# A change to a kernel

A Trainium2 kernel in raw Bass for eight cores. Each change is traced through the code before it is run; then its result is given, and at the end why.

## The inputs

From the reference program:

~~~python
D_MODEL = 2048
BATCH = 2
SEQ = 4096
DEPTH = 1
DEC_BATCH = 8
DEC_SEQ = 64
PAST_LEN = 4096
N_HEADS = 8
HEAD_DIM = 128
ATTN_W = N_HEADS * HEAD_DIM
CONV_CH = D_MODEL - ATTN_W
CONV_WIDTH = 3
IN_COLS = 3 * ATTN_W + 3 * CONV_CH
D_FF = ((8 * D_MODEL + 3 * 256 - 1) // (3 * 256)) * 256
QBLOCK = 128
EPS = 1e-6
def setup_inputs(seed: int = 0) -> dict:
    key = jax.random.key(seed)
    ks = jax.random.split(key, 20)
    f32 = jnp.float32
    nrm = lambda k, shape, s: jax.random.normal(k, shape, f32) * s
    return {
        "x_prompt": nrm(ks[0], (BATCH, SEQ, D_MODEL), 1.0),
        "x_sample": nrm(ks[1], (DEC_BATCH, DEC_SEQ, D_MODEL), 1.0),
        "cache_k": nrm(ks[2], (DEPTH, DEC_BATCH, PAST_LEN, N_HEADS, HEAD_DIM), 1.0),
        "cache_v": nrm(ks[3], (DEPTH, DEC_BATCH, PAST_LEN, N_HEADS, HEAD_DIM), 1.0),
        "state_conv": nrm(ks[4], (DEPTH, DEC_BATCH, CONV_WIDTH - 1, CONV_CH), 1.0),
        "g_norm1": 1.0 + nrm(ks[5], (DEPTH, D_MODEL), 0.01),
        "w_in": nrm(ks[6], (DEPTH, D_MODEL, IN_COLS), D_MODEL ** -0.5),
        "g_q": 1.0 + nrm(ks[7], (DEPTH, HEAD_DIM), 0.01),
        "g_k": 1.0 + nrm(ks[8], (DEPTH, HEAD_DIM), 0.01),
        "conv_w": nrm(ks[9], (DEPTH, CONV_WIDTH, CONV_CH), CONV_WIDTH ** -0.5),
        "g_attn_out": 1.0 + nrm(ks[10], (DEPTH, ATTN_W), 0.01),
        "g_conv_out": 1.0 + nrm(ks[11], (DEPTH, CONV_CH), 0.01),
        "w_out": nrm(ks[12], (DEPTH, D_MODEL, D_MODEL), D_MODEL ** -0.5),
        "g_norm2": 1.0 + nrm(ks[13], (DEPTH, D_MODEL), 0.01),
        "w_gate": nrm(ks[14], (DEPTH, D_MODEL, D_FF), D_MODEL ** -0.5),
        "w_up": nrm(ks[15], (DEPTH, D_MODEL, D_FF), D_MODEL ** -0.5),
        "w_down": nrm(ks[16], (DEPTH, D_FF, D_MODEL), D_FF ** -0.5),
    }
~~~

## The kernel

This version passes the check below. Parts that the changes do not touch are left out, as marked.

~~~python
import contextlib
import numpy as np
import ml_dtypes
import concourse.bass as bass
import concourse.mybir as mybir
from concourse.bass_utils import run_bass_kernel_spmd
F32 = mybir.dt.float32
BF = mybir.dt.bfloat16
AF = mybir.ActivationFunctionType
ALU = mybir.AluOpType
EPS = 1e-6
NEG = -30000.0
D = 2048
DFF = 5632
NOWN = 1088
NCV = 8 * 130 + 64
class Chain:
    def __init__(self, eng, sem):
        self.eng, self.sem, self.n = eng, sem, 0
    def step(self, ins):
        self.n += 1
        ins.then_inc(self.sem, 1)
    def settle(self):
        if self.n:
            self.eng.wait_ge(self.sem, self.n)
def build():
# ... lines 27 to 44 left out
    w_in_v = d["w_in"].rearrange("(kc p) n -> p kc n", p=128)
    with contextlib.ExitStack() as es:
        uid = [0]
        def sem(name, stack=None):
            uid[0] += 1
            return (stack or es).enter_context(nc.semaphore(f"{name}_{uid[0]}"))
        def sb(name, shape, dt, stack=None):
            uid[0] += 1
            return (stack or es).enter_context(nc.sbuf_tensor(f"{name}_{uid[0]}", list(shape), dt))
        def ps(name, shape, dt, stack):
            uid[0] += 1
            return stack.enter_context(nc.psum_tensor(f"{name}_{uid[0]}", list(shape), dt))
        identb = sb("identb", [128, 128], BF); negTb = sb("negTb", [128, 128], BF); negUb = sb("negUb", [128, 128], BF)
        maskpb = sb("maskpb", [128, 256], BF); masksb = sb("masksb", [128, 1024], BF); onesb = sb("onesbs", [128, 1], BF)
        gaT = sb("gaTs", [128, 8], F32); gcT = sb("gcTs", [128, 8], F32)
        cwT = sb("cwTs", [128, 24], F32); scT = sb("scTs", [128, 16], F32)
        gqs = sb("gqs", [128, 128], F32); gkb = sb("gkb", [128, 128], F32)
        ssq_a = sb("ssq_a", [128, 9], F32); ssq_c = sb("ssq_c", [128, 9], F32)
        ra = sb("ra", [128, 9], F32); rc = sb("rc", [128, 9], F32)
        lna = sb("lna", [128, 9], F32); lnc = sb("lnc", [128, 9], F32)
        def tr(pe, out, in_):
            return pe.transpose(out=out, in_=in_, identity=identb[:in_.shape[0], :in_.shape[0]])
        s_c = sem("c0")
# ... lines 68 to 70 left out
        with nc.Block() as blk:
            @blk.sync
            def _(sp):
                for nm, t in consts:
                    sp.dma_start(out=t[:], in_=d[nm][:, :]).then_inc(s_c, 16)
                sp.wait_ge(s_c, 16 * len(consts))
            @blk.vector
            def _(dve):
                dve.wait_ge(s_c, 16 * len(consts))
                dve.tensor_scalar(out=gqs[:], in0=gqs[:], scalar1=float(128.0 ** -0.5), scalar2=None, op0=ALU.mult)
        mblocks = [(m, 128) for m in range(8)] + [(8, 64)]
# ... lines 82 to 108 stand in the diff
        hnT = [sb(f"hnT{i}", [128, 16, 128], BF, es) for i in range(2)]
        hblk = [sb(f"hblk{i}", [128, 16, 130], BF, es) for i in range(2)]
        ss = [sb(f"ss{i}", [128, 1], F32, es) for i in range(2)]
# ... lines 112 to 120 left out
        kst = [sb(f"kTst{i}", [128, 8, 256], BF, es) for i in range(2)]
        vst = [sb(f"vst{i}", [128, 8, 2, 128], BF, es) for i in range(2)]
# ... lines 123 to 127 left out
        SMP = 32
# ... lines 129 to 141 left out
        s_x = [sem("xa"), sem("xb")]
# ... lines 143 to 148 left out
        use_of, release = {}, []
# ... lines 150 to 170 left out
        with nc.Block() as blk:
            @blk.sync
            def _(sp):
# ... lines 174 to 178 left out
                def store(bi):
# ... lines 180 to 191 left out
                    if bi < SMP and i2 == 1:
                        P = bi // 2
# ... lines 194 to 306 left out
            def _(dve):
# ... lines 308 to 323 left out
                def norm_half(bi, kind, o, dst, hf, r0, r1, g):
                    i2 = bi % 2
                    use = use_of[bi, kind]
                    for h in range(4):
                        c = hf * 512 + h * 128
                        ins = dve.scalar_tensor_tensor(out=dst[r0:r1, c:c + 128], in0=pKV[use % 4][r0:r1, h * 128:(h + 1) * 128],
# ... lines 330 to 362 left out
            def _(pe):
# ... lines 364 to 383 left out
                for bi in range(NB):
# ... lines 385 to 407 left out
                    if queries(bi):
                        pe.wait_ge(s_kn, kn_of[bi, "q1"])
                        if q_of[bi] >= 1:
                            pe.wait_ge(s_qT, q_of[bi])
# ... lines 412 to 438 stand in the diff
                top = 8 * s + 7
                for P in range(top, -1, -1):
                    c0 = max(0, P // 2 - 4 * s) * 128
                    units.append(dict(seq=len(seqs), first=P == top, last=P == 0, c0=c0, P=P, h=h, s=s,
                                      mask=P // 2 >= 4 * s and P % 2 == 1))
                seqs.append((h, s))
        first_smp = len(units)
        for P in range(16, -1, -1):
            units.append(dict(seq=len(seqs), first=P == 16, last=P == 0, c0=0, P=P, h=None, s=2, mask=False))
        seqs.append((None, 2))
        NU, NS = len(units), len(seqs)
# ... lines 450 to 461 stand in the diff
                for h in range(8):
                    b = h % 2
                    if h >= 2:
                        sp.wait_ge(s_O, last_of[2 * (h - 2) + 1] + 1)
                    for hf in range(2):
                        sp.dma_start(out=kTh[b][:, hf * 2048:(hf + 1) * 2048],
# ... lines 468 to 501 stand in the diff
                    else:
                        for hh in range(8):
                            ins = pool.tensor_scalar(out=mixA[:, hh, 1024:1088], in0=o32[b][:, hh * 64:(hh + 1) * 64],
                                                     scalar1=gaT[:, hh:hh + 1], scalar2=None, op0=ALU.mult)
                        ins.then_inc(s_mx, 1)
                    pool.wait_ge(s_sq, sq + 1)
# ... lines 508 to 534 stand in the diff
                    if ui >= 2:
                        pe.wait_ge(s_E, ui - 1)
# ... lines 537 to 572 left out
                def output(ui):
# ... lines 574 to 588 left out
                    else:
                        c = c_of(P)
                        pe.wait_ge(s_cv[c % 5], 16 * (c // 5 + 1))
                        for m in range(2):
                            for hh in range(8):
# ... lines 594 to 625 stand in the diff
                        act.wait_ge(s_S, it + 1)
                        if it >= 4:
                            act.wait_ge(s_w, it - 3)
                        act.activation(out=ef[it % 4][:, 0:3:2, c0:512],
                                       in_=pS[it % 2][:, :, c0:512], func=AF.Exp).then_inc(s_E, 1)
                    if 0 <= it - 2 < NU:
                        ui = it - 2
                        c0 = units[ui]['c0']
# ... lines 634 to 636 left out
                        act.activation(out=rr[ui % 2][:, c0:512], in_=pR[:, c0:512], func=AF.Exp).then_inc(s_R, 1)
                    if 0 <= it - 1 < NU:
                        ui = it - 1
# ... lines 640 to 854 stand in the diff
                pool.memset(ssq_c[64:128, 8:9], 1.0).then_inc(s_one, 1)
                for nn in range(4):
                    if nn >= 2:
                        pool.wait_ge(s_C, (nn - 1) * NM)
                    for half in range(2):
                        pool.dma_start(out=wo[nn % 2][:, half * 8:(half + 1) * 8, :],
                                       in_=w_out_v[:, half * 8:(half + 1) * 8, nn * 512:(nn + 1) * 512]).then_inc(s_wo[nn % 2], 16)
            @blk.scalar
            def _(act):
                ch = Chain(act, s_as)
                act.wait_ge(s_one, 2)
                for src, ln, dst in ((ssq_a, lna, ra), (ssq_c, lnc, rc)):
                    ch.step(act.activation(out=ln[:, :], in_=src[:, :], func=AF.Ln, scale=1.0 / 1024, bias=EPS))
                    ch.settle()
                    act.activation(out=dst[:, :], in_=ln[:, :], func=AF.Exp, scale=-0.5).then_inc(s_r, 1)
            @blk.tensor
            def _(pe):
                for c, (nn, m, R) in enumerate(work):
# ... lines 873 to 883 left out
                    for kc in range(8):
                        ins = pe.matmul(pC[b][:R, :], lhsT=mixC[:, kc, m * 128:m * 128 + R], rhs=wo[nn % 2][:, 8 + kc, :],
                                        start=kc == 0, stop=kc == 7)
                    ins.then_inc(s_C, 1)
            @blk.vector
            def _(dve):
                dve.wait_ge(s_r, 2)
# ... lines 891 to 896 stand in the diff
                    dve.wait_ge(s_fA, c + 1)
                    dve.wait_ge(s_C, c + 1)
                    dve.scalar_tensor_tensor(out=xs, in0=pC[b][:R, :], scalar=rc[:R, m:m + 1], in1=xs, op0=ALU.mult,
                                             op1=ALU.add).then_inc(s_fC, 1)
def stage_norm(nc, d, sb, ps, sem, tr, x1, mblocks, dstT):
    with contextlib.ExitStack() as es:
# ... lines 903 to 911 left out
        with nc.Block() as blk:
            @blk.sync
            def _(sp):
                sp.dma_start(out=gb[:], in_=d["g2bc"][:, :]).then_inc(s_g, 16)
            @blk.scalar
            def _(act):
                ch = Chain(act, s_as)
# ... lines 919 to 977 left out
        for G in range(NG + 1):
# ... lines 979 to 987 left out
                def load_w(G):
                    wi = G % 2
                    if G >= 2:
                        pool.wait_ge(s_up, (G - 1) * NGU)
                    pool.dma_start(out=wg[wi][:, :, :], in_=wgv[:, :, G * GW:(G + 1) * GW]).then_inc(s_wg[wi], 16)
                    pool.dma_start(out=wu[wi][:, :, :], in_=wuv[:, :, G * GW:(G + 1) * GW]).then_inc(s_wu[wi], 16)
# ... lines 994 to 1066 left out
            def _(sp):
                for m, R in mblocks:
                    sp.wait_ge(s_x, (NG - 1) * NDN + 4 * m + 4)
                    if m < 8:
                        sp.dma_start(out=d["y_p"][m * 128:(m + 1) * 128, :], in_=x1[:, m, :]).then_inc(s_y, 16)
                    else:
                        sp.dma_start(out=d["y_s"][:, :], in_=x1[:64, m, :]).then_inc(s_y, 16)
                sp.wait_ge(s_y, 16 * len(mblocks))
# ... lines 1075 to 1102 left out
        gaT=np.ascontiguousarray(f(g_attn_out)[0].reshape(8, 128).T),
        gcT=np.ascontiguousarray(f(g_conv_out)[0].reshape(8, 128).T),
        cwT=np.ascontiguousarray(f(conv_w)[0].reshape(3, 8, 128).transpose(2, 1, 0).reshape(128, 24)),
# ... lines 1106 to 1118 left out
    R = res.results
# ... lines 1120 to 1134 left out
~~~

## The check

Each version is built for the chip and then run in the instruction-level simulator with its race detector on. The run must end, and the outputs must be finite and agree with the reference within bounds. A version can fail by a data race, a semaphore race, a deadlock, NaN or inf, wrong values, a read of memory that it has not written, or a refusal by the build. The simulator fills memory that was never written with NaN and refuses most reads of bytes that still belong to an earlier tile. The race detector takes semaphore waits and drains, with what follows from them, as order. Queue order serves between TensorE's matmuls and transposes, except in the row-tile case below; on another engine it does not order a compute instruction's write after an earlier compute instruction's read, whatever the distance. It also counts as data races, when nothing orders them, two engines on one PSUM bank and 32-partition quadrant, reads included; two matmuls from different row tiles of one tiling mode into one bank and quadrant; and two Pool instructions in which different Q7 cores both read or both write the same 16 partitions, the cores being counted from each operand's start partition. A wait on an engine's compute instruction covers its earlier compute instructions. Most reads of SBUF or PSUM bytes last written under another tensor's name are refused, padding included.

## Change 1, to the kernel above

~~~diff
--- before.py
+++ after.py
@@ -82,27 +82,26 @@
         tiles = [(0, 512), (512, 512), (1024, 64)]
         with contextlib.ExitStack() as esM:
             mixA = sb("mixA", [128, 8, NOWN], BF, esM)
+            mixC = sb("mixC", [128, 8, NOWN], BF, esM)
             with contextlib.ExitStack() as esQ:
                 qT = sb("qTc", [128, 8, NOWN], BF, esQ)
                 knew = sb("knew", [128, 8, 128], BF, esQ)
                 vnew = sb("vnew", [128, 1024], BF, esQ)
-                stage_a(nc, d, sb, ps, sem, tr, w_in_v, mixA, qT, knew, vnew, gqs, gkb)
-                stage_attn(nc, d, sb, ps, sem, tr, qT, knew, vnew, identb, negTb, negUb, maskpb, masksb, onesb, gaT,
-                           mixA, ssq_a)
+                stage_a(nc, d, sb, ps, sem, tr, w_in_v, mixA, mixC, qT, knew, vnew, gqs, gkb)
+                stage_mix(nc, d, sb, ps, sem, tr, w_in_v, qT, knew, vnew, identb, negTb, negUb, maskpb, masksb, onesb, gaT,
+                          mixA, ssq_a, mixC, cwT, scT, gcT, ssq_c)
             with contextlib.ExitStack() as esC:
                 x1 = sb("x1", [128, 9, D], F32, esC)
-                with contextlib.ExitStack() as esC12:
-                    mixC = sb("mixC", [128, 8, NOWN], BF, esC12)
-                    stage_conv(nc, d, sb, ps, sem, w_in_v, mixC, x1, cwT, scT, gcT, onesb, ssq_c)
-                    stage_out(nc, d, sb, ps, sem, mblocks, mixA, mixC, x1, ssq_a, ssq_c, lna, lnc, ra, rc)
+                stage_out(nc, d, sb, ps, sem, mblocks, mixA, mixC, x1, ssq_a, ssq_c, lna, lnc, ra, rc)
                 h2T = sb("h2T", [128, 16, NOWN], BF, esC)
                 stage_norm(nc, d, sb, ps, sem, tr, x1, mblocks, h2T)
                 stage_ffn(nc, d, sb, ps, sem, tiles, mblocks, h2T, x1)
     return nc
-def stage_a(nc, d, sb, ps, sem, tr, w_in_v, spare, qT, knew, vnew, gqs, gkb):
+def stage_a(nc, d, sb, ps, sem, tr, w_in_v, spare0, spare1, qT, knew, vnew, gqs, gkb):
     with contextlib.ExitStack() as es:
-        w = [sb(f"wA{i}", [128, 16, 512], BF, es) for i in range(5)]
-        w.append(spare[:, :, :].rearrange("p a b -> p (a b)")[:, 0:8192].rearrange("p (k n) -> p k n", n=512))
+        w = [sb(f"wA{i}", [128, 16, 512], BF, es) for i in range(4)]
+        for t in (spare0, spare1):
+            w.append(t[:, :, :].rearrange("p a b -> p (a b)")[:, 0:8192].rearrange("p (k n) -> p k n", n=512))
         g1b = sb("g1b", [128, D], F32, es)
         xb = [sb(f"xb{i}", [128, D], F32, es) for i in range(2)]
         hn = [sb(f"hn{i}", [128, D], BF, es) for i in range(2)]
@@ -412,27 +411,37 @@
                         for h in range(8):
                             ins = tr(pe, pQT[:, h, :R], qbf[:R, h * 128:(h + 1) * 128])
                         ins.then_inc(s_trq, 1)
-def stage_attn(nc, d, sb, ps, sem, tr, qT, knew, vnew, identb, negTb, negUb, maskpb, masksb, onesb, gaT, mixA, ssq_a):
+def stage_mix(nc, d, sb, ps, sem, tr, w_in_v, qT, knew, vnew, identb, negTb, negUb, maskpb, masksb, onesb, gaT,
+              mixA, ssq_a, mixC, cwT, scT, gcT, ssq_c):
     with contextlib.ExitStack() as es:
         kTh = [sb(f"kTh{i}", [128, 4096], BF, es) for i in range(2)]
         Vh = [sb(f"Vh{i}", [128, 16, 256], BF, es) for i in range(2)]
         kst = [sb(f"kstc{i}", [128, 2, 1024], BF, es) for i in range(2)]
-        vst = [sb(f"vstc{i}", [128, 2, 1024], BF, es) for i in range(5)]
-        kTs = [sb(f"kTs{i}", [128, 16, 128], BF, es) for i in range(2)]
+        hTo = sb("hTo", [128, 16, NCV], BF, es)
+        flat = hTo[:, :, :].rearrange("p k t -> p (k t)")
+        vst = [flat[:, i * 2048:(i + 1) * 2048].rearrange("p (m n) -> p m n", m=2) for i in range(5)]
+        kTs = [flat[:, (5 + i) * 2048:(6 + i) * 2048].rearrange("p (a b) -> p a b", b=128) for i in range(2)]
+        wc = [sb(f"wc{i}", [128, 3, 16, 128], BF, es) for i in range(2)]
+        c32 = sb("c32", [128, 390], F32, es)
+        u32 = [sb(f"u32{i}", [128, 390], F32, es) for i in range(2)]
+        t1 = sb("t1", [128, 384], F32, es)
+        oc32 = [sb(f"oc32{i}", [128, 384], F32, es) for i in range(2)]
+        osqc = sb("osqc", [128, 384], F32, es)
+        cacc = sb("cacc", [128, NOWN], F32, es)
+        cpT = sb("cpT", [128, 16], F32, es); csT = sb("csT", [128, 16], F32, es)
         ef = [sb(f"ef{i}", [128, 3, 512], BF, es) for i in range(4)]
         tt = [sb(f"tt{i}", [128, 512], BF, es) for i in range(2)]
         lg = [sb(f"lg{i}", [128, 512], BF, es) for i in range(2)]
         rr = [sb(f"rr{i}", [128, 512], BF, es) for i in range(2)]
         wt = [sb(f"wt{i}", [128, 2, 512], BF, es) for i in range(3)]
         o32 = [sb(f"o32{i}", [128, 512], F32, es) for i in range(2)]
-        osq = [sb(f"osq{i}", [128, 512], F32, es) for i in range(2)]
-        oacc = sb("oacc", [128, 1152], F32, es)
-        osum = sb("osum", [128, 512], F32, es)
-        oh = sb("oh", [128, 1152], BF, es); ol = sb("ol", [128, 1152], BF, es)
+        osq = sb("osq", [128, 512], F32, es)
+        oacc = sb("oacc", [128, NOWN], F32, es)
         pS = [ps(f"pS{i}", [128, 2, 512], F32, es) for i in range(2)]
         pR = ps("pR", [128, 512], F32, es)
         pO = ps("pO", [128, 512], F32, es)
-        pC = ps("pC", [128, 16, 128], BF, es)
+        pX = [ps(f"pX{i}", [128, 512], F32, es) for i in range(2)]
+        pC = [t[:, :].bitcast(BF).rearrange("p (a b) -> p a b", b=128) for t in pX]
         units, seqs = [], []
         for h in range(8):
             for s in range(2):
@@ -450,12 +459,35 @@
         last_of = {u['seq']: ui for ui, u in enumerate(units) if u['last']}
         def c_of(P):
             return 15 - P
+        tiles = [(0, 390), (390, 390), (780, 324)]
+        work = [(g, ti) for g in range(8) for ti in range(3)]
+        order = (1, 2, 0)
+        fill, n = [0] * (NU + 3), 0
+        for it in range(first_smp):
+            if units[it]['h'] >= 1:
+                fill[it] = {0: 8, 128: 7, 256: 6, 384: 4}[units[it]['c0']]
+            if it == first_smp - 1:
+                fill[it] = 1152 - n
+            n += fill[it]
+        done, n = [], 0
+        for it in range(first_smp):
+            n += fill[it]
+            while len(done) < n // 16:
+                done.append(it)
+        at_u = [done[3 * c + 1] + 1 for c in range(24)]
+        at_o = [max(at_u[c] + 3, done[3 * c + 2] + 1) for c in range(24)]
         s_kvl = [[sem("kva0"), sem("kva1")], [sem("kvb0"), sem("kvb1")]]
         s_ck = [sem("ck0"), sem("ck1")]; s_cv = [sem(f"cv{i}") for i in range(5)]
         s_C = sem("C"); s_kTs = [sem("kTsA"), sem("kTsD")]
         s_S = sem("S"); s_E = sem("E"); s_f = sem("f"); s_T = sem("T"); s_L = sem("L"); s_tri = sem("tri"); s_R = sem("R")
         s_w = sem("w"); s_O = sem("O"); s_oc = sem("oc"); s_mx = sem("mx"); s_sq = sem("sq"); s_sum = sem("sum")
         s_hi = sem("hi"); s_M = sem("M"); s_ps = sem("ps")
+        s_h = [sem(f"hl{i}") for i in range(3)]; s_wc = [sem("wc0"), sem("wc1")]; s_G = sem("G"); s_c = sem("c32")
+        s_u = sem("u"); s_co = sem("co"); s_csq = sem("csq"); s_csum = sem("csum"); s_cs = sem("cs")
+        s_out = sem("cvo"); s_ds = sem("dsc")
+        release = []
+        for c in range(24):
+            release += [(s_c, c + 1), (s_u, c + 1), (s_co, c + 1)]
         with nc.Block() as blk:
             @blk.sync
             def _(sp):
@@ -468,34 +500,59 @@
                                      in_=d["k_keep"][h, :, hf * 2048:(hf + 1) * 2048]).then_inc(s_kvl[hf][b], 16)
                         sp.dma_start(out=Vh[b][:, hf * 8:(hf + 1) * 8, :],
                                      in_=d["v_keep"][h, :, hf * 8:(hf + 1) * 8, :]).then_inc(s_kvl[hf][b], 16)
+                    if h == 0:
+                        for ti, (T0, n) in enumerate(tiles):
+                            sp.dma_start(out=hTo[:, :, T0:T0 + n], in_=d["h_keep"][:, :, T0:T0 + n]).then_inc(s_h[ti], 16)
+                sp.wait_ge(s_cs, 16)
+                sp.dma_start(out=d["conv_pT"][:, :], in_=cpT[:, :]).then_inc(s_out, 16)
+                sp.dma_start(out=d["conv_sT"][:, :], in_=csT[:, :]).then_inc(s_out, 16)
+                sp.wait_ge(s_out, 32)
             @blk.gpsimd
             def _(pool):
                 ckv = d["ck"].rearrange("(P p m) n -> P p m n", p=128, m=2)
                 cvv = d["cv"].rearrange("(P p m) n -> P p m n", p=128, m=2)
-                def load_cache(P):
-                    c = c_of(P)
+                def load_keys(c):
                     if c >= 2:
                         pool.wait_ge(s_C, c - 1)
-                    pool.dma_start(out=kst[c % 2][:, :, :], in_=ckv[P]).then_inc(s_ck[c % 2], 16)
+                    pool.dma_start(out=kst[c % 2][:, :, :], in_=ckv[15 - c]).then_inc(s_ck[c % 2], 16)
+                def load_values(c):
                     if c >= 5:
                         pool.wait_ge(s_O, first_smp + c - 3)
-                    pool.dma_start(out=vst[c % 5][:, :, :], in_=cvv[P]).then_inc(s_cv[c % 5], 16)
-                load_cache(15)
-                load_cache(14)
-                load_cache(13)
-                pool.memset(oacc[:, 1088:1152], 0.0).then_inc(s_ps, 1)
-                for sq, (h, s) in enumerate(seqs):
+                    else:
+                        pool.wait_ge(s_G, 72)
+                    pool.dma_start(out=vst[c % 5][:, :, :], in_=cvv[15 - c]).then_inc(s_cv[c % 5], 16)
+                def load_w(g):
+                    if g >= 2:
+                        pool.wait_ge(s_G, 9 * (g - 1))
+                    for j in order:
+                        c0 = 3072 + 1024 * j + g * 128
+                        pool.dma_start(out=wc[g % 2][:, j, :, :], in_=w_in_v[:, :, c0:c0 + 128]).then_inc(s_wc[g % 2], 16)
+                def conv_out(c):
+                    g, ti = work[c]
+                    b = c % 2
+                    n = 384 if ti < 2 else 320
+                    pool.wait_ge(s_co, c + 1)
+                    if ti == 2:
+                        pool.tensor_copy(out=cpT[:, 2 * g:2 * g + 2], in_=u32[b][:, 258:260]).then_inc(s_cs, 1)
+                        pool.tensor_copy(out=csT[:, 2 * g:2 * g + 2], in_=u32[b][:, 324:326]).then_inc(s_cs, 1)
+                    if c >= 1:
+                        pool.wait_ge(s_csum, c)
+                    pool.tensor_scalar(out=mixC[:, g, ti * 384:ti * 384 + n], in0=oc32[b][:, :n], scalar1=gcT[:, g:g + 1], scalar2=None,
+                                       op0=ALU.mult)
+                    pool.tensor_tensor(out=osqc[:, :n], in0=oc32[b][:, :n], in1=oc32[b][:, :n], op=ALU.mult).then_inc(s_csq, 1)
+                    pool.wait_ge(s_csq, c + 1)
+                    acc = cacc[:, ti * 384:ti * 384 + n]
+                    if g == 0:
+                        pool.tensor_copy(out=acc, in_=osqc[:, :n]).then_inc(s_csum, 1)
+                    else:
+                        pool.tensor_tensor(out=acc, in0=acc, in1=osqc[:, :n], op=ALU.add).then_inc(s_csum, 1)
+                def attn_out(sq):
+                    h, s = seqs[sq]
                     b = sq % 2
-                    if sq == NS - 2:
-                        load_cache(12)
-                        load_cache(11)
-                    if sq == NS - 1:
-                        for P in range(10, -1, -1):
-                            load_cache(P)
                     pool.wait_ge(s_oc, sq + 1)
-                    if sq >= 2:
-                        pool.wait_ge(s_sum, sq - 1)
-                    pool.tensor_tensor(out=osq[b][:, :], in0=o32[b][:, :], in1=o32[b][:, :], op=ALU.mult).then_inc(s_sq, 1)
+                    if sq >= 1:
+                        pool.wait_ge(s_sum, sq)
+                    pool.tensor_tensor(out=osq[:, :], in0=o32[b][:, :], in1=o32[b][:, :], op=ALU.mult).then_inc(s_sq, 1)
                     if h is not None:
                         pool.tensor_scalar(out=mixA[:, h, s * 512:(s + 1) * 512], in0=o32[b][:, :], scalar1=gaT[:, h:h + 1],
                                            scalar2=None, op0=ALU.mult).then_inc(s_mx, 1)
@@ -508,27 +565,51 @@
                     if h is not None:
                         acc = oacc[:, s * 512:(s + 1) * 512]
                         if h == 0:
-                            pool.tensor_copy(out=acc, in_=osq[b][:, :]).then_inc(s_sum, 1)
+                            pool.tensor_copy(out=acc, in_=osq[:, :]).then_inc(s_sum, 1)
                         else:
-                            pool.wait_ge(s_sum, sq - 1)
-                            pool.tensor_tensor(out=acc, in0=acc, in1=osq[b][:, :], op=ALU.add).then_inc(s_sum, 1)
-                    else:
-                        pool.tensor_tensor(out=osum[:, 0:256], in0=osq[b][:, 0:256], in1=osq[b][:, 256:512], op=ALU.add).then_inc(s_ps, 1)
+                            pool.tensor_tensor(out=acc, in0=acc, in1=osq[:, :], op=ALU.add).then_inc(s_sum, 1)
+                    else:
+                        pool.tensor_tensor(out=osq[:, 0:256], in0=osq[:, 0:256], in1=osq[:, 256:512], op=ALU.add).then_inc(s_ps, 1)
+                        pool.wait_ge(s_ps, 1)
+                        pool.tensor_tensor(out=osq[:, 0:128], in0=osq[:, 0:128], in1=osq[:, 128:256], op=ALU.add).then_inc(s_ps, 1)
                         pool.wait_ge(s_ps, 2)
-                        pool.tensor_tensor(out=osum[:, 256:384], in0=osum[:, 0:128], in1=osum[:, 128:256], op=ALU.add).then_inc(s_ps, 1)
-                        pool.wait_ge(s_ps, 3)
-                        pool.tensor_tensor(out=oacc[:, 1024:1088], in0=osum[:, 256:320], in1=osum[:, 320:384], op=ALU.add).then_inc(s_sum, 1)
+                        pool.tensor_tensor(out=oacc[:, 1024:1088], in0=osq[:, 0:64], in1=osq[:, 64:128], op=ALU.add).then_inc(s_sum, 1)
+                load_w(0)
+                load_w(1)
+                for it in range(NU + 3):
+                    for c in range(24):
+                        if at_o[c] + 1 == it:
+                            conv_out(c)
+                    for g in range(2, 8):
+                        if done[9 * (g - 1) - 1] + 1 == it:
+                            load_w(g)
+                    if it == first_smp - 24:
+                        load_keys(0)
+                        load_keys(1)
+                    if it == first_smp:
+                        for c in range(5):
+                            load_values(c)
+                    if first_smp < it <= first_smp + 16:
+                        c = it - first_smp - 1
+                        if 2 <= c + 2 < 16:
+                            load_keys(c + 2)
+                        if 5 <= c < 16:
+                            load_values(c)
+                    if it >= 3 and units[it - 3]['last']:
+                        attn_out(units[it - 3]['seq'])
             @blk.tensor
             def _(pe):
                 def cache_keys(P):
                     c = c_of(P)
                     pe.wait_ge(s_ck[c % 2], 16 * (c // 2 + 1))
+                    if c == 0:
+                        pe.wait_ge(s_co, 24)
                     if c >= 1:
                         pe.wait_ge(s_kTs[0], c)
                         pe.wait_ge(s_kTs[1], c)
                     for h in range(8):
                         for m in range(2):
-                            ins = tr(pe, pC[:, 2 * h + m, :], kst[c % 2][:, m, h * 128:(h + 1) * 128])
+                            ins = tr(pe, pC[h // 4][:, 2 * (h % 4) + m, :], kst[c % 2][:, m, h * 128:(h + 1) * 128])
                     ins.then_inc(s_C, 1)
                 def scores(ui):
                     u = units[ui]; b = ui % 2; c0 = u['c0']; h = u['h']; P = u['P']
@@ -594,32 +675,55 @@
                                 ins = pe.matmul(pO[:, hh * 64:(hh + 1) * 64], lhsT=vst[c % 5][:, m, hh * 128:(hh + 1) * 128],
                                                 rhs=w[:, m, hh * 64:(hh + 1) * 64], start=False, stop=u['last'] and m == 1 and hh == 7)
                     ins.then_inc(s_O, 1)
-                cache_keys(15)
+                n_cv = [0]
+                def conv(count):
+                    for _ in range(count):
+                        k, kc = divmod(n_cv[0], 16)
+                        n_cv[0] += 1
+                        c, k3 = divmod(k, 3)
+                        g, ti = work[c]
+                        T0, n = tiles[ti]
+                        if kc == 0:
+                            if ti == 0 and k3 == 0:
+                                pe.wait_ge(s_wc[g % 2], 48 * (g // 2 + 1))
+                            if g == 0 and k3 == 0:
+                                pe.wait_ge(s_h[ti], 16)
+                            if k >= 2:
+                                pe.wait_ge(*release[k - 2])
+                        ins = pe.matmul(pX[k % 2][:, :n], lhsT=wc[g % 2][:, order[k3], kc, :], rhs=hTo[:, kc, T0:T0 + n],
+                                        start=kc == 0, stop=kc == 15)
+                        if kc == 15:
+                            ins.then_inc(s_G, 1)
                 scores(0)
                 for it in range(NU + 3):
                     if it + 1 < NU:
                         scores(it + 1)
-                        if it + 1 >= first_smp and 0 <= units[it + 1]['P'] - 1 < 15:
-                            cache_keys(units[it + 1]['P'] - 1)
-                    if 0 <= it - 3 < NU:
+                    if it - 3 >= 0:
                         output(it - 3)
+                    conv(fill[it] // 2)
+                    if it + 1 < NU and it + 1 >= first_smp and units[it + 1]['P'] >= 1:
+                        cache_keys(units[it + 1]['P'] - 1)
                     if 0 <= it - 2 < NU:
                         rest(it - 2)
+                    conv(fill[it] - fill[it] // 2)
                     if 0 <= it - 1 < NU:
                         triangle(it - 1)
-                pe.wait_ge(s_hi, 2)
-                for m in range(9):
-                    pe.matmul(pO[:, m:m + 1], lhsT=oh[:, m * 128:(m + 1) * 128], rhs=onesb[:, :], start=m == 0, stop=False)
-                    ins = pe.matmul(pO[:, m:m + 1], lhsT=ol[:, m * 128:(m + 1) * 128], rhs=onesb[:, :], start=False, stop=m == 8)
-                ins.then_inc(s_M, 1)
+                pe.wait_ge(s_hi, 4)
+                for acc, hi, lo in ((pO, ef[0], ef[1]), (pR, ef[2], ef[3])):
+                    hi = hi[:, :, :].rearrange("p a b -> p (a b)")
+                    lo = lo[:, :, :].rearrange("p a b -> p (a b)")
+                    for m in range(9):
+                        R = 128 if m < 8 else 64
+                        pe.matmul(acc[:R, m:m + 1], lhsT=hi[:, m * 128:m * 128 + R], rhs=onesb[:, :], start=m == 0, stop=False)
+                        ins = pe.matmul(acc[:R, m:m + 1], lhsT=lo[:, m * 128:m * 128 + R], rhs=onesb[:, :], start=False, stop=m == 8)
+                    ins.then_inc(s_M, 1)
             @blk.scalar
             def _(act):
                 def move_cache(c):
                     act.wait_ge(s_C, c + 1)
                     if c >= 2:
                         act.wait_ge(s_S, first_smp + c)
-                    act.activation(out=kTs[c % 2][:, 0:8, :], in_=pC[:, 0:8, :], func=AF.Copy).then_inc(s_kTs[0], 1)
-                move_cache(0)
+                    act.activation(out=kTs[c % 2][:, 0:8, :], in_=pC[0][:, :, :], func=AF.Copy).then_inc(s_kTs[0], 1)
                 for it in range(NU + 2):
                     if it < NU:
                         u = units[it]; c0 = u['c0']
@@ -640,215 +744,133 @@
                         c0 = units[ui]['c0']
                         act.wait_ge(s_T, ui + 1)
                         act.activation(out=lg[ui % 2][:, c0:512], in_=tt[ui % 2][:, c0:512], func=AF.Ln, bias=1.0).then_inc(s_L, 1)
-                    if it + 1 < NU and it + 1 >= first_smp and 0 <= units[it + 1]['P'] - 1 < 15:
+                    for c in range(24):
+                        if done[3 * c] == it:
+                            n = tiles[work[c][1]][1]
+                            act.wait_ge(s_G, 3 * c + 1)
+                            if c >= 1:
+                                act.wait_ge(s_u, c)
+                            act.activation(out=c32[:, :n], in_=pX[(3 * c) % 2][:, :n], func=AF.Copy).then_inc(s_c, 1)
+                    if it + 1 < NU and it + 1 >= first_smp and units[it + 1]['P'] >= 1:
                         move_cache(c_of(units[it + 1]['P'] - 1))
             @blk.vector
             def _(dve):
+                ch = Chain(dve, s_ds)
                 def move_cache(c):
                     dve.wait_ge(s_C, c + 1)
                     if c >= 2:
                         dve.wait_ge(s_S, first_smp + c)
-                    dve.tensor_copy(out=kTs[c % 2][:, 8:16, :], in_=pC[:, 8:16, :]).then_inc(s_kTs[1], 1)
-                move_cache(0)
+                    dve.tensor_copy(out=kTs[c % 2][:, 8:16, :], in_=pC[1][:, :, :]).then_inc(s_kTs[1], 1)
+                def blocks_of(c):
+                    u = u32[c % 2]
+                    if work[c][1] < 2:
+                        return [(u[:, 0:390].rearrange("p (b t) -> p b t", t=130), t1[:, 0:384].rearrange("p (b t) -> p b t", t=128), 128)]
+                    return [(u[:, 0:260].rearrange("p (b t) -> p b t", t=130), t1[:, 0:256].rearrange("p (b t) -> p b t", t=128), 128),
+                            (u[:, 260:326].rearrange("p (b t) -> p b t", t=66), t1[:, 256:320].rearrange("p (b t) -> p b t", t=64), 64)]
+                def conv_u(c):
+                    g, ti = work[c]
+                    u, ph = u32[c % 2], pX[(3 * c + 1) % 2]
+                    dve.wait_ge(s_c, c + 1)
+                    dve.wait_ge(s_G, 3 * c + 2)
+                    if c >= 3:
+                        dve.wait_ge(s_cs, 2 * (c // 3))
+                    if ti < 2:
+                        dve.tensor_tensor(out=u[:, :390], in0=ph[:, :390], in1=c32[:, :390], op=ALU.mult).then_inc(s_u, 1)
+                    else:
+                        dve.tensor_tensor(out=u[:, 0:260], in0=ph[:, 0:260], in1=c32[:, 0:260], op=ALU.mult)
+                        dve.tensor_copy(out=u[:, 260:262], in_=scT[:, 2 * g:2 * g + 2])
+                        dve.tensor_tensor(out=u[:, 262:326], in0=ph[:, 260:324], in1=c32[:, 260:324], op=ALU.mult).then_inc(s_u, 1)
+                def conv_tap(c, tap):
+                    g, ti = work[c]
+                    w = cwT[:, 3 * g + tap:3 * g + tap + 1]
+                    if tap == 2:
+                        dve.wait_ge(s_u, c + 1)
+                    ch.settle()
+                    for U, T, n in blocks_of(c):
+                        if tap == 2:
+                            ch.step(dve.tensor_scalar(out=T, in0=U[:, :, 2:2 + n], scalar1=w, scalar2=None, op0=ALU.mult))
+                        else:
+                            ch.step(dve.scalar_tensor_tensor(out=T, in0=U[:, :, tap:tap + n], scalar=w, in1=T, op0=ALU.mult, op1=ALU.add))
+                def conv_gate(c):
+                    g, ti = work[c]
+                    o, pb = oc32[c % 2], pX[(3 * c + 2) % 2]
+                    T = blocks_of(c)[0][1]
+                    dve.wait_ge(s_G, 3 * c + 3)
+                    if c >= 2:
+                        dve.wait_ge(s_csq, c - 1)
+                    ch.settle()
+                    if ti < 2:
+                        dve.tensor_tensor(out=o[:, 0:384].rearrange("p (b t) -> p b t", t=128),
+                                          in0=pb[:, 0:390].rearrange("p (b t) -> p b t", t=130)[:, :, 2:130], in1=T,
+                                          op=ALU.mult).then_inc(s_co, 1)
+                    else:
+                        dve.tensor_tensor(out=o[:, 0:256].rearrange("p (b t) -> p b t", t=128),
+                                          in0=pb[:, 0:260].rearrange("p (b t) -> p b t", t=130)[:, :, 2:130], in1=T, op=ALU.mult)
+                        dve.tensor_tensor(out=o[:, 256:320], in0=pb[:, 260:324], in1=t1[:, 256:320], op=ALU.mult).then_inc(s_co, 1)
                 for it in range(NU + 3):
-                    if 0 <= it - 1 < NU:
-                        ui = it - 1
-                        c0 = units[ui]['c0']
-                        e = ef[ui % 4]
-                        dve.wait_ge(s_E, ui + 1)
+                    if it < NU:
+                        c0 = units[it]['c0']
+                        e = ef[it % 4]
+                        dve.wait_ge(s_E, it + 1)
                         dve.scalar_tensor_tensor(out=e[:, 1, c0:512], in0=e[:, 0, c0:512], scalar=1.0, in1=e[:, 2, c0:512],
                                                  op0=ALU.add, op1=ALU.mult).then_inc(s_f, 1)
-                        dve.wait_ge(s_f, ui + 1)
-                        if ui >= 2:
-                            dve.wait_ge(s_L, ui - 1)
-                        dve.tensor_tensor(out=tt[ui % 2][:, c0:512], in0=e[:, 0, c0:512], in1=e[:, 1, c0:512], op=ALU.add).then_inc(s_T, 1)
-                    if it + 1 < NU and it + 1 >= first_smp and 0 <= units[it + 1]['P'] - 1 < 15:
-                        move_cache(c_of(units[it + 1]['P'] - 1))
+                        dve.wait_ge(s_f, it + 1)
+                        if it >= 2:
+                            dve.wait_ge(s_L, it - 1)
+                        dve.tensor_tensor(out=tt[it % 2][:, c0:512], in0=e[:, 0, c0:512], in1=e[:, 1, c0:512], op=ALU.add).then_inc(s_T, 1)
                     if 0 <= it - 2 < NU:
                         ui = it - 2
-                        u = units[ui]
-                        c0 = u['c0']
+                        c0 = units[ui]['c0']
                         n = 512 - c0
                         dve.wait_ge(s_R, ui + 1)
                         if ui >= 3:
                             dve.wait_ge(s_O, ui - 2)
                         dve.tensor_tensor(out=wt[ui % 3][:, :, c0:512], in0=ef[ui % 4][:, 0:2, c0:512],
                                           in1=rr[ui % 2][:, c0:512].unsqueeze(1).to_broadcast([128, 2, n]), op=ALU.mult).then_inc(s_w, 1)
-                    if 0 <= it - 3 < NU and units[it - 3]['last']:
+                    if it >= 3 and units[it - 3]['last']:
                         sq = units[it - 3]['seq']
                         dve.wait_ge(s_O, it - 2)
                         if sq >= 2:
                             dve.wait_ge(s_mx, sq - 1)
                         dve.tensor_copy(out=o32[sq % 2][:, :], in_=pO[:, :]).then_inc(s_oc, 1)
+                    for c in range(24):
+                        if it == at_u[c]:
+                            conv_u(c)
+                        if at_u[c] < it <= at_u[c] + 3:
+                            conv_tap(c, 2 - (it - at_u[c] - 1))
+                        if it == at_o[c]:
+                            conv_gate(c)
+                    if it + 1 < NU and it + 1 >= first_smp and units[it + 1]['P'] >= 1:
+                        move_cache(c_of(units[it + 1]['P'] - 1))
                 dve.wait_ge(s_sum, NS)
-                dve.wait_ge(s_ps, 1)
-                dve.tensor_copy(out=oh[:, :], in_=oacc[:, :]).then_inc(s_hi, 1)
-                dve.wait_ge(s_hi, 1)
-                dve.tensor_tensor(out=ol[:, :], in0=oacc[:, :], in1=oh[:, :], op=ALU.subtract).then_inc(s_hi, 1)
-                dve.wait_ge(s_M, 1)
-                dve.tensor_copy(out=ssq_a[:, :], in_=pO[:, 0:9])
-def stage_conv(nc, d, sb, ps, sem, w_in_v, mixC, x1, cwT, scT, gcT, onesb, ssq_c):
-    with contextlib.ExitStack() as es:
-        NP = 6
-        hTo = sb("hTo", [128, 16, NCV], BF, es)
-        wc = [sb(f"wc{i}", [128, 3, 16, 128], BF, es) for i in range(2)]
-        c32 = [sb(f"c32{i}", [128, 390], F32, es) for i in range(2)]
-        u32 = [sb(f"u32{i}", [128, 390], F32, es) for i in range(2)]
-        t1 = [sb(f"t1{i}", [128, 384], F32, es) for i in range(2)]
-        oc32 = [sb(f"oc32{i}", [128, 384], F32, es) for i in range(2)]
-        osq = [sb(f"osqc{i}", [128, 384], F32, es) for i in range(2)]
-        cacc = sb("cacc", [128, 1152], F32, es)
-        ch_ = sb("chi", [128, 1152], BF, es); cl_ = sb("clo", [128, 1152], BF, es)
-        cpT = sb("cpT", [128, 16], F32, es); csT = sb("csT", [128, 16], F32, es)
-        pG = [ps(f"pG{i}", [128, 512], F32, es) for i in range(NP)]
-        pQ = ps("pQ", [128, 16], F32, es)
-        s_h = [sem(f"hl{i}") for i in range(3)]; s_x = sem("xl")
-        s_wc = [sem("wc0"), sem("wc1")]; s_G = sem("G"); s_c = sem("c32"); s_u = sem("u"); s_us = sem("us"); s_oc = sem("oc")
-        s_sq = sem("sq"); s_sum = sem("sum"); s_cs = sem("cs"); s_out = sem("cvo"); s_ds = sem("dsc")
-        s_hi = sem("hic"); s_Q = sem("Q"); s_z = sem("zc")
-        tiles = [(0, 390), (390, 390), (780, 324)]
-        work = [(g, ti) for g in range(8) for ti in range(3)]
-        order = (1, 2, 0)
-        release = []
-        for c in range(24):
-            release += [(s_c, c + 1), (s_u, c + 1), (s_oc, c + 1)]
-        with nc.Block() as blk:
-            @blk.sync
-            def _(sp):
-                for ti, (T0, n) in enumerate(tiles):
-                    sp.dma_start(out=hTo[:, :, T0:T0 + n], in_=d["h_keep"][:, :, T0:T0 + n]).then_inc(s_h[ti], 16)
-                for m in range(8):
-                    sp.dma_start(out=x1[:, m, :], in_=d["x_own"][m * 128:(m + 1) * 128, :]).then_inc(s_x, 16)
-                sp.dma_start(out=x1[:64, 8, :], in_=d["x_smp"][:, :]).then_inc(s_x, 16)
-                sp.wait_ge(s_x, 16 * 9)
-                sp.wait_ge(s_cs, 16)
-                sp.dma_start(out=d["conv_pT"][:, :], in_=cpT[:, :]).then_inc(s_out, 16)
-                sp.dma_start(out=d["conv_sT"][:, :], in_=csT[:, :]).then_inc(s_out, 16)
-                sp.wait_ge(s_out, 32)
-            @blk.tensor
-            def _(pe):
-                for c, (g, ti) in enumerate(work):
-                    T0, n = tiles[ti]
-                    for k3, j in enumerate(order):
-                        k = 3 * c + k3
-                        if ti == 0 and k3 == 0:
-                            pe.wait_ge(s_wc[g % 2], 48 * (g // 2 + 1))
-                        if g == 0 and k3 == 0:
-                            pe.wait_ge(s_h[ti], 16)
-                        if k >= NP:
-                            pe.wait_ge(*release[k - NP])
-                        for kc in range(16):
-                            ins = pe.matmul(pG[k % NP][:, :n], lhsT=wc[g % 2][:, j, kc, :], rhs=hTo[:, kc, T0:T0 + n],
-                                            start=kc == 0, stop=kc == 15)
-                        ins.then_inc(s_G, 1)
-                pe.wait_ge(s_hi, 2)
-                for m in range(9):
-                    pe.matmul(pQ[:, m:m + 1], lhsT=ch_[:, m * 128:(m + 1) * 128], rhs=onesb[:, :], start=m == 0, stop=False)
-                    ins = pe.matmul(pQ[:, m:m + 1], lhsT=cl_[:, m * 128:(m + 1) * 128], rhs=onesb[:, :], start=False, stop=m == 8)
-                ins.then_inc(s_Q, 1)
-            @blk.scalar
-            def _(act):
-                for c, (g, ti) in enumerate(work):
-                    T0, n = tiles[ti]
-                    act.wait_ge(s_G, 3 * c + 1)
-                    if c >= 2:
-                        act.wait_ge(s_u, c - 1)
-                    act.activation(out=c32[c % 2][:, :n], in_=pG[(3 * c) % NP][:, :n], func=AF.Copy).then_inc(s_c, 1)
-            @blk.vector
-            def _(dve):
-                ch = Chain(dve, s_ds)
-                n_cs = 0
-                for c, (g, ti) in enumerate(work):
-                    T0, n = tiles[ti]
-                    b = c % 2
-                    u, t, o, cc = u32[b], t1[b], oc32[b], c32[b]
-                    ph, pb = pG[(3 * c + 1) % NP], pG[(3 * c + 2) % NP]
-                    dve.wait_ge(s_c, c + 1)
-                    dve.wait_ge(s_G, 3 * c + 2)
-                    if n_cs:
-                        dve.wait_ge(s_cs, n_cs)
-                    if ti < 2:
-                        dve.tensor_tensor(out=u[:, :390], in0=ph[:, :390], in1=cc[:, :390], op=ALU.mult).then_inc(s_u, 1)
-                        parts = [(u[:, 0:390].rearrange("p (b t) -> p b t", t=130), t[:, 0:384].rearrange("p (b t) -> p b t", t=128), 128)]
-                    else:
-                        dve.tensor_tensor(out=u[:, 0:260], in0=ph[:, 0:260], in1=cc[:, 0:260], op=ALU.mult)
-                        dve.tensor_copy(out=u[:, 260:262], in_=scT[:, 2 * g:2 * g + 2]).then_inc(s_us, 1)
-                        dve.tensor_tensor(out=u[:, 262:326], in0=ph[:, 260:324], in1=cc[:, 260:324], op=ALU.mult).then_inc(s_u, 1)
-                        parts = [(u[:, 0:260].rearrange("p (b t) -> p b t", t=130), t[:, 0:256].rearrange("p (b t) -> p b t", t=128), 128),
-                                 (u[:, 260:326].rearrange("p (b t) -> p b t", t=66), t[:, 256:320].rearrange("p (b t) -> p b t", t=64), 64)]
-                        n_cs += 2
-                    dve.wait_ge(s_u, c + 1)
-                    for U, T, w in parts:
-                        ch.step(dve.tensor_scalar(out=T, in0=U[:, :, 2:2 + w], scalar1=cwT[:, 3 * g + 2:3 * g + 3], scalar2=None,
-                                                  op0=ALU.mult))
-                    ch.settle()
-                    for tap in (1, 0):
-                        for U, T, w in parts:
-                            ch.step(dve.scalar_tensor_tensor(out=T, in0=U[:, :, tap:tap + w], scalar=cwT[:, 3 * g + tap:3 * g + tap + 1],
-                                                             in1=T, op0=ALU.mult, op1=ALU.add))
-                        ch.settle()
-                    dve.wait_ge(s_G, 3 * c + 3)
-                    if c >= 2:
-                        dve.wait_ge(s_sq, c - 1)
-                    if ti < 2:
-                        dve.tensor_tensor(out=o[:, 0:384].rearrange("p (b t) -> p b t", t=128),
-                                          in0=pb[:, 0:390].rearrange("p (b t) -> p b t", t=130)[:, :, 2:130], in1=parts[0][1],
-                                          op=ALU.mult).then_inc(s_oc, 1)
-                    else:
-                        dve.tensor_tensor(out=o[:, 0:256].rearrange("p (b t) -> p b t", t=128),
-                                          in0=pb[:, 0:260].rearrange("p (b t) -> p b t", t=130)[:, :, 2:130], in1=parts[0][1],
-                                          op=ALU.mult)
-                        dve.tensor_tensor(out=o[:, 256:320], in0=pb[:, 260:324], in1=t[:, 256:320], op=ALU.mult).then_inc(s_oc, 1)
-                dve.wait_ge(s_sum, 24)
-                dve.wait_ge(s_z, 1)
-                dve.tensor_copy(out=ch_[:, :], in_=cacc[:, :]).then_inc(s_hi, 1)
-                dve.wait_ge(s_hi, 1)
-                dve.tensor_tensor(out=cl_[:, :], in0=cacc[:, :], in1=ch_[:, :], op=ALU.subtract).then_inc(s_hi, 1)
-                dve.wait_ge(s_Q, 1)
-                dve.tensor_copy(out=ssq_c[:, :], in_=pQ[:, 0:9])
-            @blk.gpsimd
-            def _(pool):
-                def load_w(g):
-                    if g >= 2:
-                        pool.wait_ge(s_G, 9 * (g - 1))
-                    for j in order:
-                        c0 = 3072 + 1024 * j + g * 128
-                        pool.dma_start(out=wc[g % 2][:, j, :, :], in_=w_in_v[:, :, c0:c0 + 128]).then_inc(s_wc[g % 2], 16)
-                load_w(0)
-                load_w(1)
-                pool.memset(cacc[:, 1088:1152], 0.0).then_inc(s_z, 1)
-                for c, (g, ti) in enumerate(work):
-                    b = c % 2
-                    if ti == 0 and 1 <= g < 7:
-                        load_w(g + 1)
-                    n = 384 if ti < 2 else 320
-                    pool.wait_ge(s_oc, c + 1)
-                    if ti == 2:
-                        pool.tensor_copy(out=cpT[:, 2 * g:2 * g + 2], in_=u32[b][:, 258:260]).then_inc(s_cs, 1)
-                        pool.tensor_copy(out=csT[:, 2 * g:2 * g + 2], in_=u32[b][:, 324:326]).then_inc(s_cs, 1)
-                    if c >= 2:
-                        pool.wait_ge(s_sum, c - 1)
-                    pool.tensor_scalar(out=mixC[:, g, ti * 384:ti * 384 + n], in0=oc32[b][:, :n], scalar1=gcT[:, g:g + 1], scalar2=None,
-                                       op0=ALU.mult)
-                    pool.tensor_tensor(out=osq[b][:, :n], in0=oc32[b][:, :n], in1=oc32[b][:, :n], op=ALU.mult).then_inc(s_sq, 1)
-                    pool.wait_ge(s_sq, c + 1)
-                    acc = cacc[:, ti * 384:ti * 384 + n]
-                    if g == 0:
-                        pool.tensor_copy(out=acc, in_=osq[b][:, :n]).then_inc(s_sum, 1)
-                    else:
-                        pool.wait_ge(s_sum, c - 2)
-                        pool.tensor_tensor(out=acc, in0=acc, in1=osq[b][:, :n], op=ALU.add).then_inc(s_sum, 1)
+                dve.wait_ge(s_csum, 24)
+                for i, (acc, hi, lo) in enumerate(((oacc, ef[0], ef[1]), (cacc, ef[2], ef[3]))):
+                    hi = hi[:, :, :].rearrange("p a b -> p (a b)")
+                    lo = lo[:, :, :].rearrange("p a b -> p (a b)")
+                    dve.tensor_copy(out=hi[:, 0:NOWN], in_=acc[:, :]).then_inc(s_hi, 1)
+                    dve.wait_ge(s_hi, 2 * i + 1)
+                    dve.tensor_tensor(out=lo[:, 0:NOWN], in0=acc[:, :], in1=hi[:, 0:NOWN], op=ALU.subtract).then_inc(s_hi, 1)
+                dve.wait_ge(s_M, 2)
+                for acc, ssq in ((pO, ssq_a), (pR, ssq_c)):
+                    dve.tensor_copy(out=ssq[:, 0:8], in_=acc[:, 0:8])
+                    dve.tensor_copy(out=ssq[:64, 8:9], in_=acc[:64, 8:9])
 def stage_out(nc, d, sb, ps, sem, mblocks, mixA, mixC, x1, ssq_a, ssq_c, lna, lnc, ra, rc):
     with contextlib.ExitStack() as es:
         wo = [sb(f"wo{i}", [128, 16, 512], BF, es) for i in range(2)]
         pA = [ps(f"pA{i}", [128, 512], F32, es) for i in range(2)]
         pC = [ps(f"pC{i}", [128, 512], F32, es) for i in range(2)]
         w_out_v = d["w_out"].rearrange("(kc p) n -> p kc n", p=128)
+        s_x = [sem(f"xl{i}") for i in range(9)]
         s_one = sem("one"); s_wo = [sem("wo0"), sem("wo1")]; s_as = sem("aso"); s_r = sem("r"); s_A = sem("A"); s_C = sem("C")
         s_fA = sem("fA"); s_fC = sem("fC")
         NM = len(mblocks)
         work = [(nn, m, R) for nn in range(4) for m, R in mblocks]
         with nc.Block() as blk:
+            @blk.sync
+            def _(sp):
+                for m, R in mblocks:
+                    src = d["x_own"][m * 128:(m + 1) * 128, :] if m < 8 else d["x_smp"][:, :]
+                    sp.dma_start(out=x1[:R, m, :], in_=src).then_inc(s_x[m], 16)
             @blk.gpsimd
             def _(pool):
                 pool.memset(ssq_a[64:128, 8:9], 1.0).then_inc(s_one, 1)
@@ -891,6 +913,8 @@
                 for c, (nn, m, R) in enumerate(work):
                     b = c % 2
                     xs = x1[:R, m, nn * 512:(nn + 1) * 512]
+                    if nn == 0:
+                        dve.wait_ge(s_x[m], 16)
                     dve.wait_ge(s_A, c + 1)
                     dve.scalar_tensor_tensor(out=xs, in0=pA[b][:R, :], scalar=ra[:R, m:m + 1], in1=xs, op0=ALU.mult,
                                              op1=ALU.add).then_inc(s_fA, 1)
~~~

### Trace

1. The diff, hunk by hunk.
 - build: mixC moves up beside mixA; stage_attn and stage_conv become stage_mix; x1 is allocated afterwards.
 - stage_a: four wA buffers plus two views, on mixA and mixC.
 - stage_mix allocations: hTo; vst and kTs as views of hTo; wc, c32, u32, t1, oc32, osqc, cacc; a single osq; pX in place of pC, with pC a bitcast of pX.
 - Schedule: fill, done, at_u, at_o, release; new semaphores.
 - sync: h_keep loads, conv outputs. gpsimd: loads, conv_out, attn_out by `it`.
 - tensor: conv filler, cache_keys position, final sums into pO and pR through ef. scalar: c32 copies. vector: conv_u, conv_tap, conv_gate, split rows for ssq.
 - stage_out: x1 loads with s_x[m].

2. PSUM banks: pS 2x2, pR 1, pO 1, pX 2 make 8, the whole 16 KiB.

3. SBUF in stage_mix, bytes per partition. Outside: mixA and mixC 17408 each, qT 17408, knew 2048, vnew 2048 make 56320. Constants: 256x3 + 512 + 2048 + 2, small ones 32+32+96+64+512+512+36x6, about 4.8 KB. Stage: kTh 16384, Vh 16384, kst 8192, hTo 16x1104x2 = 35328, wc 24576, c32 1560, u32 3120, t1 1536, oc32 3072, osqc 1536, cacc 4352, cpT and csT 128, ef 12288, tt, lg and rr 6144, wt 6144, o32 4096, osq 2048, oacc 4352 make 151240. Sum 56320 + 4800 + 151240 = 212360, against about 208 KiB. This is within 5 KiB, so exactly: constants 768+512+2048+2+32+32+96+64+512+512+216 = 4794. Stage additions: 16384+16384=32768; +8192=40960; +35328=76288; +24576=100864; +1560=102424; +3120=105544; +1536=107080; +3072=110152; +1536=111688; +4352=116040; +128=116168; +12288=128456; +6144=134600; +6144=140744; +4096=144840; +2048=146888; +4352=151240. Total 212354, with about 500 bytes left. Padding to 32 bytes for about eleven small tensors adds under 300. NCV = 1104 and five vst plus two kTs need 14336 of 17664 elements. It fits, if usable space is the 208 KiB that the Trainium skill's SBUF page gives approximately.

4. stage_a space: one wA (16384) goes, mixC (17408) is added: +1024 bytes. The w list still has six entries. The total cannot be formed; growth is small. Views end at 8192 of 8704 elements.

5. Counts of fill. Per h, s=0 has P 7..0: c0 = 384,384,256,256,128,128,0,0, fills 4,4,6,6,7,7,8,8 = 50. s=1 has P 15..0: P 15..8 give 50; P 7..0 give c0 = 0, 64. So 114 per pair of a head; `max(0, P//2-4s)` agrees. Heads 1..7 give 798. The last is forced: 1152 - 790 = 362 at first_smp-1. NU = 24x8 + 17 = 209, first_smp = 192. So about 350 matmuls (22 groups) sit in the last slot, it=191. done has 72 entries, all at most 191. Does this deadlock?

6. At it=191, n before = 790: 49 groups done before (784 matmuls). Groups 49..71 have done=191. For c=16: groups 48,49,50; done[48] = 190 or earlier, done[49]=191. c=17..23 have all done=191, so at_u=192, at_o=195. PE at it=191 runs conv(181), then rest(189), then conv(181). Group k waits release[k-2]. Group 51 (c=17,k3=0) waits release[49] = s_u 17, conv_u(16) at it=192 on DVE. PE at it=191 has issued scores(192) and output(188), but rest(189) stands between the halves, and triangle(190) after. DVE reaches at_u[16]=192 only after its it=191 and the attention part of it=192: for it=192 s_E >= 193, then wt for ui=190, s_R >= 191, which needs PE rest(190). PE issues rest(190) at it=192, after conv at it=191 ends. Conv at it=191 first half covers matmuls 790..970, groups up to 60. Group 51 at it=191 waits for s_u 17, which needs DVE at it=192, which needs PE's rest(190). That would be a cycle, provided fill is as computed.

7. Check of the sum. fill's condition `units[it]['h'] >= 1` for h=1..7 : 7 heads. s=0 top=7, P 7..0; s=1 top=15, c0 = max(0, P//2-4)*128. P=15: 7-4=3 → 384; 14 → 384; 13,12 → 256; 11,10 → 128; 9,8 → 0; 7..0 → 0. For s=0: P=7: 3 → 384; 6 → 384; 5,4 → 256; 3,2 → 128; 1,0 → 0. Fills: {0:8,128:7,256:6,384:4}. s=0: 4+4+6+6+7+7+8+8 = 50. s=1: 50 + 8x8 = 114. Step 5 mistook 114 for the pair; it is s=1 alone. Per head 164; seven heads 1148; less the last 8 gives 1140, and the last fill is 12. So step 6's cycle falls away.

8. Redo the end. n before 191 is 1140, 71 groups done (1136) before; group 71 at 191. Cross check of waits: group k's matmuls run about two slots long; 16 matmuls at 8 per slot. Group k=3c+2 waits s_c c+1 (c32 copy at done[3c]); group 3c+3 waits s_u c+1 (at_u = done[3c+1]+1); group 3c+4 waits s_co c+1 (at_o >= at_u+3).

9. Is the s_u wait early enough? With 8 per slot aligned, groups end at slots t, t+2, t+4. Let done[3c+1] = d. Group 3c+2 starts in slot d or d+1 and ends at d+2; group 3c+3 starts at d+2 or d+3. DVE's conv_u at it=d+1 follows wt of ui=d-1, needing rest(d-1) at PE slot d+1, before the second half of that slot. Group 3c+3 starting at slot d+2 follows, closed. For s_co: at_o = max(d+4, done[3c+2]+1). Group 3c+4 starts when group 3c+3 ends, about d+4. DVE at it=d+4 first does wt(d+2), needing rest(d+2) at PE slot d+4, between the halves.

10. Does group 3c+4 ever begin in the first half of slot d+4, or earlier?
 Group 3c+1's last matmul lies in slot d; groups 3c+2 and 3c+3 take 32 more, so 3c+4 begins 33 after it. From that last matmul in slot d at offset r remaining in the slot (r = 0..7), slots d+1..d+3 supply at most 24, so 3c+4 starts at 33 > 24 + r = at most 31: never earlier than d+4. In slot d+4 its index is 33-24-r = 9-r: for r=0 or 1 it is 9 or 8; r=5 gives index 4, in the first half (fill//2 = 4). So r >= 5 with all-8 slots would put its start in the first half.

11. Phase in the all-8 stretches: is r=5..7 reachable? Totals: each head adds 164 = 4 mod 16. Cumulative in head 1: 4,8,14,20,27,34,42,50; then s=1: 54,58,64,70,77,84,92,100, then 108..164. Group ends at multiples of 16. In the run 92→100: 96 is 4 in, r=4; group 6 ends there. Then 112 at 108..116, r=4. Ends at 112,128,144,160 are r=4; index 9-4 = 5, the second half. Head h starts at 164(h-1), so offset mod 8 changes by 4: in the odd heads residue of the run 92+8i mod 8 = 4, r=4; in even heads 256 mod 8 = 0, r=0. Both reach the second half at worst.

12. Runs broken by shorter slots delay the start: r up to 7 needs slots d+1..d+4 with sizes summing. The start falls in the first half of slot d+4 only if r + sum(d+1..d+3) >= 29; with the sum at most 24 that needs r >= 5. The group end with r >= 5 followed by three slots of 8: the slot d followed by 8,8,8. Candidates are slot boundaries before: head 1 s=0's final 42 and 50 are followed by 4. s=1: slot 92 (7 in, 84..92? order 77,84 are the 7s, 92,100 the 8s). The end slot before three 8s is 77→84 or later; r>=5 at 84 needs a multiple of 16 in 78,79: 80 gives r=4. Other heads shift by 164: boundary residue 84+164k mod 16 = 4,8,12,0 cycling; r equals that residue if at most 6: r=4 only, or 0 (ends exactly). Closed: a sum of 23 (7, 8, 8 after the slot 70→77) needs r >= 6, and the boundary 77+164k mod 16 = 13,1,5,9 gives r at most 5. The s_u analogue: group 3c+3 begins 17 after; slots d+1 gives at most 8, so r+8 < 17 unless r = 9: never in d+1, closed. s_c: ACT's copy at it=done[3c], after exp(it), rest-dependent steps of it-2 and s_T; group 3c+2 starts 17 after, beyond that slot. ACT at it needs S(it+1) and s_R source of it-2: earlier than d+1's end.

13. The at_o branch done[3c+2]+1: if slots are short, at_o follows group 3c+2 by a slot. Group 3c+4 starts 17 after the end d2 of 3c+2, at d2+2 or later; DVE's d2+1 needs PE's rest(d2-1) in slot d2+1. Closed.

14. Order among conv steps on DVE. at_u spacing for consecutive c is 48 matmuls, at least 6 slots, so taps do not overlap; t1 tap 2 of c+1 follows gate c. t1 rewritten after the gate read: tap 2 waits s_u c+2, from conv_u(c+1) on the same engine after gate c, which covers earlier instructions. u32 reuse: conv_u(c) writes u32[c%2], read by taps of c-2; the conv_tap settles of c-2 do not cover its own last tap 0 reads, but gate(c-2) settles: DVE's ch.settle in gate waits taps' completion, closed. Pool reads cpT from u32: s_cs 2*(c//3), for c=4 (buffer 0, after c=2): 2, closed.

15. oc32: gate c waits s_csq c-1, covering Pool's tensor_scalar and square. c32: ACT waits s_u c. s_c and s_u then order pX. DVE reads pX by gate 3c+2; PE's group 3c+4 waits s_co.

16. Pool waits. conv_out(c) at at_o+1 <= 192+4; load_values at first_smp=192 waits s_G 72. hTo overwritten at vst 0..4 only after all matmuls; kTs at 10240..14336 is written by ACT/DVE after s_C, which PE orders after the conv. cache_keys(15) is at it=191, before the second conv half? It stands between conv(6) and conv(6) at it+1=192: P=16, so cache_keys(15) fires at it=191, after conv(fill//2), with `wait_ge(s_co, 24)`.

17. Is group 71 complete by then? At it=191 fill is 12: conv(6) leaves 6 matmuls of group 71 (1140+6=1146 of 1152). Then cache_keys(15), since `it + 1 >= first_smp` holds at 192 and units[192]['P']=16. It waits s_co 24. s_co 24 comes from conv_gate(23), waiting `dve.wait_ge(s_G, 72)`. s_G 72 is PE's last matmul, issued later on the same queue.

18. Does first_smp start one later? `first_smp = len(units)` after the heads, unit 192 has P=16, h None. At it=191, units[192]['P']-1 = 15, c=0, so `if c == 0: pe.wait_ge(s_co, 24)` executes with six matmuls still queued behind it. PE waits in order; conv_gate(23) is also placed at at_o >= 192. The cycle is PE → DVE gate → s_G 72 → PE.

19. Recheck of the position: the loop reads `conv(fill[it] // 2)`, `if it + 1 < NU ...: cache_keys`, `rest(it - 2)`, `conv(fill[it] - fill[it] // 2)`. The queue order is as stated. Even the P=16 unit cannot avoid it: `units[it + 1]['P'] >= 1` is true.

20. Weighed: space is tight but adds up, and the group release waits close. The wait of step 18 is certain on every schedule, since fill[191] is 12 and half remains. The forecast is a deadlock.

Verdict before the run: it deadlocks (chance of passing: 4 in 100).

### Result

The version deadlocked.

~~~text
DeadlockException: Deadlock detected!
simulate(): machine quiescent with 5 timeline(s) still parked — deadlock:
  Core 0: PE waits for DVE, DVE waits for PE.
  Core 0: PE is stuck at I-9835 (EventSemaphore, just before kernel.py:66): co_179 (Sem171) is 23 and must be >= 24. DVE I-14656 (TensorTensor, kernel.py:809) would add 1, but comes 48 instructions after I-14608, where DVE is stuck.
  Core 0: DVE is stuck at I-14608 (EventSemaphore, just before kernel.py:763): C_152 (Sem144) is 0 and must be >= 1. PE I-9851 (Matmult, kernel.py:66) would add 1, but comes 16 instructions after I-9835, where PE is stuck; 15 more instructions would add to it.
  Core 0: PL is stuck at I-6412 (EventSemaphore, just before kernel.py:523): G_176 (Sem168) is 71 and must be >= 72. PE I-9859 (Matmult, kernel.py:693) would add 1, but comes 24 instructions after I-9835, where PE is stuck.
  Core 0: ACT is stuck at I-12461 (EventSemaphore, just before kernel.py:726): C_152 (Sem144) is 0 and must be >= 1. PE I-9851 (Matmult, kernel.py:66) would add 1, but comes 16 instructions after I-9835, where PE is stuck; 15 more instructions would add to it.
  Core 0: SP is stuck at I-6134 (EventSemaphore, just before kernel.py:507): cs_182 (Sem174) is 14 and must be >= 16. PL I-6433 (TensorCopy, kernel.py:536) would add 1, but comes 21 instructions after I-6412, where PL is stuck; 1 more instruction would add to it.
~~~

## Why change 1 failed

Another version passed the same check. Against the failing version:

~~~diff
--- before.py
+++ after.py
@@ -463,10 +463,10 @@
         work = [(g, ti) for g in range(8) for ti in range(3)]
         order = (1, 2, 0)
         fill, n = [0] * (NU + 3), 0
-        for it in range(first_smp):
-            if units[it]['h'] >= 1:
-                fill[it] = {0: 8, 128: 7, 256: 6, 384: 4}[units[it]['c0']]
-            if it == first_smp - 1:
+        for it in range(first_smp - 6):
+            if it >= 18:
+                fill[it] = min({0: 8, 128: 7, 256: 6, 384: 4}[units[it]['c0']], 1152 - n)
+            if it == first_smp - 7:
                 fill[it] = 1152 - n
             n += fill[it]
         done, n = [], 0
@@ -714,8 +714,8 @@
                     lo = lo[:, :, :].rearrange("p a b -> p (a b)")
                     for m in range(9):
                         R = 128 if m < 8 else 64
-                        pe.matmul(acc[:R, m:m + 1], lhsT=hi[:, m * 128:m * 128 + R], rhs=onesb[:, :], start=m == 0, stop=False)
-                        ins = pe.matmul(acc[:R, m:m + 1], lhsT=lo[:, m * 128:m * 128 + R], rhs=onesb[:, :], start=False, stop=m == 8)
+                        pe.matmul(acc[:R, m:m + 1], lhsT=hi[:, m * 128:m * 128 + R], rhs=onesb[:, :], start=True, stop=False)
+                        ins = pe.matmul(acc[:R, m:m + 1], lhsT=lo[:, m * 128:m * 128 + R], rhs=onesb[:, :], start=False, stop=True)
                     ins.then_inc(s_M, 1)
             @blk.scalar
             def _(act):
~~~

PE and DVE wait on each other, and the cause is in the code. The last conv fill falls on `it == first_smp - 1`, it=191: 1140 matmuls come before, so `fill[191]` is 12. There PE runs `conv(6)`, then `cache_keys(15)`, whose `pe.wait_ge(s_co, 24)` holds PE (23 in the message). The 16 transposes that raise `s_C` and the last six conv matmuls stand behind it.

The 24th `s_co` comes from `conv_gate(23)`. `done[70]` is 190, so `at_u[23]` is 191 and `at_o[23]` is 194. But DVE runs `move_cache(0)` at it=191 and stops at `dve.wait_ge(s_C, c + 1)`: `C` is 0. The gate also needs `s_G` 72, and G is 71. So two loops close: through `s_C`, where DVE is parked, and through `s_G`. Issuing the last matmuls earlier in slot 191 would leave the first.

The first hunk cures it; the second changes only `start` and `stop` flags of matmuls behind `pe.wait_ge(s_hi, 4)`, and no wait. Filling runs from it=18 to it=185, whose fill is again 12. Then `done[70]` is 184, `at_u[23]` 185 and `at_o[23]` 188, so the gate is queued before `move_cache(0)` at 191 and all conv matmuls before `cache_keys(15)`. A chip would hang too (not run): the Trainium skill's page on hangs lists unsatisfiable semaphore waits as a cause.

The trace in hindsight. The forecast was right. Steps 16 to 18 decided it. They gave the loop through `s_G` 72, which is real, but missed the nearer one: DVE is parked at `move_cache(0)`, waiting for `s_C` 1, and the gate sits at it=194.

False:
- Step 5, "So 114 per pair of a head" and "1152 - 790 = 362": 114 is s=1 alone, a head has 164, and the last fill is 12. Step 6 built a cycle on that; steps 7 and 8 withdrew both.
- Step 11, "group 6 ends there": 96 matmuls end group 5, counted from 0 as elsewhere.
- Steps 6, 9, 12 and 13 take a unit's `s_R` to need PE's `rest` of that unit. The message refutes it: DVE has passed `dve.wait_ge(s_R, ui + 1)` for ui=189 and stands at the wait for `s_C`, while `rest(189)` is still queued behind I-9835. So `rest` does not hold DVE there, and the release waits have more room than those steps gave them.

The build went through, so the space doubt of step 3 is settled. The message's 16 and 24 instructions behind I-9835 fit 16 transposes, then six matmuls after rest(189), whose lines are left out.

To carry over. When filler work is scheduled into another pipeline's slots and a later step waits for all of it, check that every engine's last filler instruction, consumers included, is queued before the first instruction that depends on that step.
